# A change to a kernel

A Trainium2 kernel in Tile for eight cores. Each change is traced through the code before it is run; then its result is given, and at the end why.

## The inputs

From the reference program:

~~~python
D_MODEL = 1024
BATCH = 1
SEQ = 1024
DEPTH = 1
CHUNK = 64
N_MEM = 256
MEM_HEADS = 4
MEM_HEAD_DIM = D_MODEL // MEM_HEADS
MIX_WIDTH = D_MODEL
HG_WIDTH = MIX_WIDTH // 2
HG_HEADS = 4
HG_HEAD_DIM = HG_WIDTH // HG_HEADS
SB_WIDTH = MIX_WIDTH - HG_WIDTH
SB_HEADS = 8
SB_HEAD_DIM = SB_WIDTH // SB_HEADS
SB_BLOCK = 128
D_FF = 2816
IN_COLS = 4 * HG_WIDTH + 3 * SB_WIDTH
EPS = 1e-6
kernel_name = "hybrid_hgrn2_stickbreaking_macaron_layer"
_drawn_inputs = setup_float32
def setup_float32(seed: int = 0) -> dict:
    key = jax.random.key(0)
    ks = jax.random.split(key, 24)
    f32 = jnp.float32
    def w(k, shape, fan_in, gain=1.0):
        return (jax.random.normal(k, shape, f32) * (gain * fan_in ** -0.5)).astype(f32)
    def norm_gain(k, shape):
        return (1.0 + 0.02 * jax.random.normal(k, shape, f32)).astype(f32)
    return {
        "x": jax.random.normal(ks[0], (BATCH, SEQ, D_MODEL), f32),
        "mem": jax.random.normal(ks[1], (BATCH, N_MEM, D_MODEL), f32),
        "ffn1_norm": norm_gain(ks[2], (DEPTH, D_MODEL)),
        "ffn1_w_gu": w(ks[3], (DEPTH, D_MODEL, 2 * D_FF), D_MODEL),
        "ffn1_w_down": w(ks[4], (DEPTH, D_FF, D_MODEL), D_FF),
        "mix_norm": norm_gain(ks[5], (DEPTH, D_MODEL)),
        "w_in": w(ks[6], (DEPTH, D_MODEL, IN_COLS), D_MODEL),
        "hg_lb_raw": (0.5 * jax.random.normal(ks[7], (DEPTH + 1, HG_WIDTH), f32)).astype(f32),
        "hg_gnorm": norm_gain(ks[8], (DEPTH, HG_WIDTH)),
        "sb_gnorm": norm_gain(ks[9], (DEPTH, SB_WIDTH)),
        "w_out": w(ks[10], (DEPTH, MIX_WIDTH, D_MODEL), MIX_WIDTH),
        "mem_q_norm": norm_gain(ks[11], (DEPTH, D_MODEL)),
        "mem_kv_norm": norm_gain(ks[12], (DEPTH, D_MODEL)),
        "mem_w_q": w(ks[13], (DEPTH, D_MODEL, D_MODEL), D_MODEL),
        "mem_w_kv": w(ks[14], (DEPTH, D_MODEL, 2 * D_MODEL), D_MODEL),
        "mem_w_o": w(ks[15], (DEPTH, D_MODEL, D_MODEL), D_MODEL),
        "ffn2_norm": norm_gain(ks[16], (DEPTH, D_MODEL)),
        "ffn2_w_gu": w(ks[17], (DEPTH, D_MODEL, 2 * D_FF), D_MODEL),
        "ffn2_w_down": w(ks[18], (DEPTH, D_FF, D_MODEL), D_FF),
        "final_norm": norm_gain(ks[19], (D_MODEL,)),
    }
def setup_float32(seed=0):
    import zlib
    import numpy as np
    out = dict(_drawn_inputs(seed))
    spreads = {}
    factors = {'ffn1_norm': 5.357,
     'mix_norm': 2.816,
     'hg_gnorm': 8.0,
     'sb_gnorm': 14.311,
     'mem_q_norm': 8.0,
     'mem_kv_norm': 8.0,
     'ffn2_norm': 8.0,
     'final_norm': 8.052}
    for name, (base, spread) in spreads.items():
        noise = np.random.default_rng([zlib.crc32(name.encode()), seed]).standard_normal(out[name].shape)
        drawn = base * np.exp(spread * noise) if base else spread * noise
        out[name] = __import__('jax').numpy.asarray(drawn.astype(out[name].dtype))
    for name, factor in factors.items():
        out[name] = (out[name] * factor).astype(out[name].dtype)
    return out
def setup_inputs():
    return {k: jnp.asarray(v).astype(jnp.bfloat16) for k, v in setup_float32(0).items()}
~~~

## The kernel

This version passes the check below. Parts that the changes do not touch are left out, as marked.

~~~python
from concourse import mybir
import concourse.bass as bass
from concourse.masks import make_identity
BF = mybir.dt.bfloat16
F32 = mybir.dt.float32
H = mybir.dt.float16
A = mybir.ActivationFunctionType
ALU = mybir.AluOpType
AX = mybir.AxisListType
ET = mybir.EngineType
ALL = [list(range(8))]
EPS = 1e-6
RC = 63488
R2 = RC + 15872
R3 = R2 + 49152
E0 = 33792
# ... lines 17 to 19 left out
def kernel(tc, ins, outs):
    nc = tc.nc
    with (
        tc.sbuf_pool(name="P", bufs=1) as P,
        tc.sbuf_pool(name="R", bufs=1) as R,
# ... lines 25 to 28 left out
    ):
        body(tc, nc, ins, outs[0], P, R, PSA, PSM, PST)
def body(tc, nc, ins, out, P, R, PSA, PSM, PST):
    V, S, G, T = nc.vector, nc.scalar, nc.gpsimd, nc.tensor
    pid = nc.sync.partition_id()
    flight = []
    def rt(shape, dt, off, name):
        return R.tile(shape, dt, name=name, offset=off)
    def mm():
        return PSM.tile([128, 512], F32, name="mm")
    def acc():
        return PSA.tile([128, 512], F32, name="acc")
    def trp(dt=H):
        return PST.tile([128, 8, 128], dt, name="tr")
    def after(a, b):
# ... lines 44 to 46 left out
    def load(o, i):
        ins_ = nc.sync.dma_start(out=o, in_=i)
        if len(flight) >= IN_FLIGHT:
            after(ins_, flight[-IN_FLIGHT])
        flight.append(ins_)
        return ins_
    def copy(eng, o, i):
        if eng is S:
            S.activation(o, i, A.Copy)
        else:
            eng.tensor_copy(o, i)
    def bc(ap, n):
        return ap.unsqueeze(2).to_broadcast([ap.shape[0], ap.shape[1], n])
    def mid_bc(ap, n, m):
        return ap.unsqueeze(1).to_broadcast([ap.shape[0], n, m])
    def bcast(cc, dst, src, sem, kind="rearrange", pattern="R p S f -> S p R f"):
        cc.remote_dma_broadcast_einops(dst[0:src.shape[0]], src[:], remote_sem=sem, **{kind: pattern})
    r1 = rt([128, 8, 256], H, RC, "r1")
    r2 = rt([128, 8, 96], H, RC + 4096, "r2")
    qT = rt([128, 8, 128], H, RC + 5632, "qT")
    kT = rt([128, 8, 128], H, RC + 7680, "kT")
# ... lines 68 to 70 left out
    ir = rt([128, 8, 64], H, RC + 14848, "ir")
    kva = P.tile([128, 8, 512], H, name="kva")
    osr = P.tile([128, 8, 64], H, name="osr")
    ohr = P.tile([128, 8, 64], H, name="ohr")
    for t_ in (qT, kT):
        G.memset(t_[64:128, :, :], 0.0)
    x3 = ins["x"][0].rearrange("(t p) c -> t p c", p=128)
    xs = [rt([128, 1024], BF, 2048 * t, f"x{t}") for t in range(8)]
    wg1 = rt([128, 8, 704], BF, 32768, "wg1")
    wg1h = wg1[:].bitcast(H)
# ... lines 81 to 87 stand in the diff
        S.dma_start(out=vrow[8 * i + 8:8 * i + 16, :], in_=ins[n][0].rearrange("(k p) -> k p", p=128))
    S.dma_start(out=vrow[40:44, :], in_=ins["sb_gnorm"][0].rearrange("(k p) -> k p", p=128))
    S.dma_start(out=vrow[44:46, :], in_=ins["hg_lb_raw"][:, :])
    for kh in range(2):
# ... lines 92 to 97 stand in the diff
        load(wg1[:, :, 512 + 96 * two:608 + 96 * two], wgv[:, :, two, bass.ds(pid * 96 + 2048, 96)])
    zer = P.tile([128, 128], BF, name="zer")
    V.memset(zer[:], 0.0)
    warm = P.tile([128, 512], BF, name="hT")
    V.memset(warm[:], 0.0)
    def keep_warm(n, rhs):
        ps = mm()
        for _ in range(n):
            T.matmul(ps[:], zer[:], rhs, start=True, stop=True)
    keep_warm(10, warm[:])
    ident = P.tile([128, 128], BF, name="ident")
# ... lines 109 to 114 stand in the diff
    V.memset(epst[:], EPS)
    mhalf = P.tile([128, 8], F32, name="mhalf")
    V.memset(mhalf[:], -0.5)
    def pow_rstd(dst):
        V.tensor_scalar(dst, dst, 1.0 / 1024, EPS, op0=ALU.mult, op1=ALU.add)
        G.tensor_tensor(dst, dst, mhalf[:, 0:dst.shape[1]], op=ALU.pow)
    vps = trp(BF)
    T.transpose(vps[:, 0, 0:8], vrow[0:8, :], ident[0:8, 0:8])
    vt0 = P.tile([128, 8], F32, name="vt0")
    V.tensor_copy(vt0[:], vps[:, 0, 0:8])
    cc1 = tc.collective(replica_groups=ALL,
                        shared_outs=[t[:] for t in (r1, r2, kva, fr, vr, qr, ir, ohr, osr)] + [qT[0:64], kT[0:64]], sems=9)
    with cc1 as cc:
        s_r1, s_r2, s_kv, s_f, s_sb, s_q, s_iv, s_oh, s_os = cc.sems
        ss1 = P.tile([128, 8], F32, name="ss1")
        sqj = P.tile([128, 1024], BF, name="sqj")
        a1 = rt([128, 8, 256], H, 44032, "a1")
        a2 = rt([128, 8, 96], H, 48128, "a2")
        sil = P.tile([128, 512], H, name="sil")
        xT = []
        def prep(t):
            S.activation(sqj[:], xs[t][:], A.Square, accum_out=ss1[:, t:t + 1])
            pow_rstd(ss1[:, t:t + 1])
            xt = rt([128, 8, 128], BF, 16384 + 2048 * t, f"xT{t}")
            ps = trp(BF)
            for k in range(8):
# ... lines 141 to 159 stand in the diff
        mT = [P.tile([128, 8, 128], H, name="xr0"), P.tile([128, 8, 128], H, name="mT1")]
        wd1 = []
        wdv = ins["ffn1_w_down"][0].rearrange("(n two p) c -> n p two c", p=128, two=2)
        for n in range(11):
            w = rt([128, 2, 1024], BF, R2 + 4096 * n, f"wd1_{n}")
            for two in range(2):
                load(w[:, two, :], wdv[n][:, two, :])
            wd1.append(w)
            if n == 1:
                memv = ins["mem"][0].rearrange("(t p) c -> p t c", p=128)
                for t in range(2):
                    load(mem[:, t, :], memv[:, t, :])
            if n == 8:
                xown = rt([128, 1024], BF, 53760, "xown")
                load(xown[:], ins["x"][0][bass.ds(pid * 128, 128), :])
        winv = ins["w_in"][0].rearrange("(k p) c -> p k c", p=128)
        wg_in = {}
        for i, (n, c0) in enumerate((("f", 512), ("sq", 2048), ("sk", 2560), ("q", 0), ("i", 1024), ("sv", 3072), ("g", 1536))):
            w = rt([128, 8, 512], BF, R3 + 8192 * i, f"win_{n}")
            for half in range(4):
                ks = slice(2 * half, 2 * half + 2)
                load(w[:, ks, :], winv[:, ks, c0:c0 + 512])
# ... lines 182 to 196 stand in the diff
                G.affine_select(out=trii[:], in_=trii[:], compare_op=ALU.is_ge, fill=0.0, base=0,
                                pattern=[[-1, 128]], channel_multiplier=1)
                mstr = P.tile([128, 128], H, name="mstr")
                G.memset(mstr[:], 1.0)
                G.affine_select(out=mstr[:], in_=mstr[:], compare_op=ALU.is_gt, fill=0.0, base=0,
                                pattern=[[1, 128]], channel_multiplier=-1)
                mincl = P.tile([128, 128], H, name="mincl")
                G.memset(mincl[:], 1.0)
                G.affine_select(out=mincl[:], in_=mincl[:], compare_op=ALU.is_ge, fill=0.0, base=0,
                                pattern=[[1, 128]], channel_multiplier=-1)
                mneg = P.tile([128, 128], BF, name="mneg")
                G.memset(mneg[:], 0.0)
                G.affine_select(out=mneg[:], in_=mneg[:], compare_op=ALU.is_gt, fill=-1e6, base=0,
                                pattern=[[1, 128]], channel_multiplier=-1)
                mpos = P.tile([128, 128], BF, name="mpos")
                G.memset(mpos[:], 0.0)
                G.affine_select(out=mpos[:], in_=mpos[:], compare_op=ALU.is_gt, fill=1e6, base=0,
                                pattern=[[1, 128]], channel_multiplier=-1)
                vps = trp(BF)
                T.transpose(vps[:, 0, 0:46], vrow[:, :], ident[0:46, 0:46])
                vt = P.tile([128, 46], F32, name="vt")
                V.tensor_copy(vt[:], vps[:, 0, 0:46])
            if t == 3:
                for k in range(8):
                    V.tensor_scalar(wg1h[:, k, 512:704], wg1[:, k, 512:704], vt0[:, k:k + 1], None, op0=ALU.mult)
        for m in range(2):
            S.activation(sqj[:], mem[:, m, :], A.Square, accum_out=ssm[:, m:m + 1])
# ... lines 224 to 230 stand in the diff
        aT = rt([128, 22, 128], H, 57856, "aT")
        r1f = r1[:].rearrange("p r f -> p (r f)")
        r2f = r2[:].rearrange("p r f -> p (r f)")
        def transposes(dst, src, c0, n, eng):
            ps = trp()
            for c in range(n):
# ... lines 237 to 246 stand in the diff
        S.preload_act_table_set("natural_log_exp_and_others")
        lbw = P.tile([128, 8], F32, name="lbw")
        V.tensor_tensor(lbw[:, 0:1], vt[:, 44:45], vt[:, 45:46], op=ALU.subtract)
        V.tensor_scalar(lbw[:, 1:2], lbw[:, 0:1], 40.0, -40.0, op0=ALU.min, op1=ALU.max)
        S.activation(lbw[:, 2:3], lbw[:, 1:2], A.Exp)
# ... lines 252 to 263 stand in the diff
            V.scalar_tensor_tensor(xout[:, sl], y[:], scale, xin[:, sl], op0=ALU.mult, op1=ALU.add)
            S.activation(sqj[:, sl], xout[:, sl], A.Square, accum_out=ssr[:, col + h:col + h + 1])
        def rstd_of(dst, col, pool):
            V.tensor_tensor(dst, ssr[:, col:col + 1], ssr[:, col + 1:col + 2], op=ALU.add)
            if pool:
                pow_rstd(dst)
# ... lines 270 to 302 stand in the diff
        sks = rt([64, 8, 128], H, 36864, "sks")
        vs = rt([128, 8, 64], H, 38912, "vs")
        fs = rt([128, 8, 128], H, 39936, "fs")
        qs = rt([128, 8, 128], H, 41984, "qs")
        is_ = rt([128, 8, 64], H, 44032, "is")
        def proj_hg(psv, dst):
            for d in range(2):
                V.tensor_tensor(dst[:].rearrange("p (h d) t -> p h d t", d=2)[:, :, d, :], psv,
                                mid_bc(rbf[:], 4, 128), op=ALU.mult)
        def proj_sb(psv, dst):
            d4 = dst[:].rearrange("d (c h) t -> d c h t", h=2)
            for hh in range(2):
                p0 = slice(64 * hh, 64 * hh + 64)
                V.tensor_tensor(d4[:, :, hh, :], psv[p0], mid_bc(rbf[p0], 4, 128), op=ALU.mult)
        def proj_N(n, dst):
            ps = mm()
# ... lines 319 to 325 stand in the diff
        proj_hg(pf, fs)
        bcast(cc, fr, fs, s_f)
        proj_sb(col_proj(wg_in["sq"], 0, h2T), sqs)
        bcast(cc, qT, sqs, s_sb)
        proj_sb(col_proj(wg_in["sk"], 0, h2T), sks)
        bcast(cc, kT, sks, s_sb)
        cc.wait_inc(s_f, 16, acquire=[fr[:]])
        e = rt([128, 1024], F32, 18432, "e")
        L1 = rt([128, 1024], F32, 22528, "L1")
# ... lines 335 to 338 left out
        V.tensor_scalar(frf, frf, -1.0, 44.0, op0=ALU.mult, op1=ALU.min)
        S.activation(e[:], frf, A.Exp)
        S.activation(L1[:], e[:], A.Ln, bias=1.0)
        S.activation(L2[:], e[:], A.Ln, scale=lbw[:, 5:6], bias=1.0)
        Lk = rt([128, 1024], F32, 53248, "Lk")
        V.scalar_tensor_tensor(Lk[:], frf, lbw[:, 3:4], L1[:], op0=ALU.subtract, op1=ALU.subtract)
        proj_hg(col_proj(wg_in["q"], 0, h2T), qs)
        bcast(cc, qr, qs, s_q)
        proj_N("i", is_[:].rearrange("p s f -> p (s f)"))
        bcast(cc, ir, is_, s_iv)
        proj_N("sv", vs[:].rearrange("p s f -> p (s f)"))
        bcast(cc, vr, vs, s_iv)
        wkv = rt([128, 8, 2, 128], BF, RC, "wkv")
        wkvv = ins["mem_w_kv"][0].rearrange("(k p) (two c) -> p k two c", p=128, two=2)
        ghg = rt([128, 512], BF, 58880, "ghg")
        load(ghg[:], ins["hg_gnorm"][0].partition_broadcast(128))
        wout = rt([128, 8, 1024], BF, R2, "wout")
        wmq = rt([128, 8, 1024], BF, R2 + 16384, "wmq")
        wmo = rt([128, 8, 1024], BF, R2 + 32768, "wmo")
        for w, n in ((wout, "w_out"), (wmq, "mem_w_q"), (wmo, "mem_w_o")):
            wvw = ins[n][0].rearrange("(k p) c -> p k c", p=128)
            for q in range(8):
                load(w[:, q, :], wvw[:, q, :])
        wg2 = []
        wg2v = ins["ffn2_w_gu"][0].rearrange("(k p) (two b c) -> p k two b c", p=128, two=2, b=8)
        def load_wg2(b):
            w = rt([128, 2, 8, 352], BF, R3 + 11264 * b if b < 5 else 11264 * (b - 5), f"wg2_{b}")
            for two in range(2):
                for kh in range(2):
                    load(w[:, two, 4 * kh:4 * kh + 4, :], wg2v[:, 4 * kh:4 * kh + 4, two, b, :])
            wg2.append(w)
        load_wg2(0)
        for two in range(2):
            load(wkv[:, :, two, :], wkvv[:, :, two, bass.ds(pid * 128, 128)])
        load_wg2(1)
# ... lines 374 to 379 stand in the diff
        mids = B4[:, :, :, 15]
        D = rt([128, 1024], F32, 26624, "D")
        Eq = rt([128, 1024], BF, 45056, "Eq")
        Kb = rt([128, 8, 4, 32], BF, 47104, "Kb")
        Qm = rt([128, 1024], BF, 49152, "Qm")
# ... lines 385 to 411 stand in the diff
            c = 0
            n = (8 - j) * 128
            while c < n:
                w = min(512, n - c)
                pieces.append((j, c, w))
                c += w
        for j, c, w in pieces:
            ps = mm()
            o = off[j] + c
            T.matmul(ps[:, 0:w], kT[:, j, :], qTf[:, j * 128 + c:j * 128 + c + w], start=True, stop=(c > 0),
                     skip_group_check=True)
            if c == 0:
                T.matmul(ps[:, 0:128], ident[:], mneg[:], start=False, stop=True, skip_group_check=True)
            S.activation(sp[:, o:o + w], ps[:, 0:w], A.Softplus, scale=0.125)
            lo = max(c, 128)
            if lo < c + w:
                V.tensor_tensor(sp[:, off[j] + lo:o + w], sp[:, off[j] + lo:o + w],
                                sp[:, off[j + 1] + lo - 128:off[j + 1] + c + w - 128], op=ALU.add)
# ... lines 430 to 440 stand in the diff
            ki = rt([128, 8, i + 1, 32], BF, ko, f"ki{i}")
            eng.tensor_tensor(ki[:], Kb[:, :, 0:i + 1, :],
# ... lines 443 to 449 stand in the diff
        oss = rt([128, 8, 64], H, 30720, "oss")
        ohs = rt([128, 8, 64], H, 31744, "ohs")
        op_ = acc()
        opv = op_[:].rearrange("p (c v) -> p c v", c=8)
        def hg_state():
            ps = trp(BF)
            for c in range(8):
                T.transpose(ps[:, c, :], Ki[3][:, c, :, :].rearrange("p i t -> p (i t)"), ident[:])
            cc.wait_inc(s_q, 16, acquire=[qr[:]])
            V.tensor_copy(KdN[:], ps[:])
            V.tensor_tensor(Qm[:], qrf, Eq[:], op=ALU.mult)
            V.tensor_tensor(Qi[:, 1:8, :, :].rearrange("p c i t -> p (c i) t"),
                            Qm4[:, 1:8, :, :].rearrange("p c i t -> p (c i) t"),
                            bc(fsh[:].rearrange("p c i -> p (c i)"), 32), op=ALU.mult)
        def hg_kv():
            cc.wait_inc(s_iv, 32, acquire=[ir[:], vr[:]])
            kvp = mm()
            kvp3 = kvp[:].rearrange("p (v c) -> p v c", c=8)
            for c in range(8):
                T.matmul(kvp3[:, :, c], KdN[:, c, :], ir[:, c, :], start=True, stop=True, skip_group_check=True)
            V.tensor_tensor_scan(Sal[:].rearrange("p v c -> p (v c)"), dcb[:].rearrange("p v c -> p (v c)"),
                                 kvp[:], 0.0, op0=ALU.mult, op1=ALU.add)
        def hg_att(g):
            ps = mm()
            psv = ps[:].rearrange("p (c t) -> p c t", c=4)
            T.matmul(ps[:], zer[:], Qm[:, 0:512], start=True, stop=False, skip_group_check=True)
            for cc_ in range(4):
                c = 4 * g + cc_
                for i in range(4):
                    n = 32 * (i + 1)
                    T.matmul(psv[0:n, cc_, 32 * i:32 * i + 32],
                             Ki[i][:, c, 0:i + 1, :].rearrange("p i t -> p (i t)"), Qm4[:, c, i, :],
                             start=False, stop=(cc_ == 3 and i == 3), skip_group_check=True)
            V.tensor_tensor(At[:, 4 * g:4 * g + 4, :], psv, mid_bc(mincl[:], 4, 128), op=ALU.mult)
        def hg_out():
            for c in range(8):
                T.matmul(opv[:, c, :], At[:, c, :], ir[:, c, :], start=True, stop=(c == 0))
                if c:
                    T.matmul(opv[:, c, :], Qi[:, c, :, :].rearrange("p i t -> p (i t)"), Sal[:, :, c - 1],
                             start=False, stop=True)
            V.tensor_copy(ohs[:].rearrange("p c v -> p (c v)"), op_[:])
            bcast(cc, ohr, ohs, s_oh)
        ops = acc()
        def sb_weights(j, c, w):
            ps = mm()
            o = off[j] + c
            T.matmul(ps[:, 0:w], kT[:, j, :], qTn[:, j * 128 + c:j * 128 + c + w], start=True, stop=False,
                     skip_group_check=True)
            if c == 0:
                T.matmul(ps[:, 0:128], ident[:], mpos[:], start=False, stop=False, skip_group_check=True)
            lo = max(c, 128)
            if lo < c + w:
                T.matmul(ps[:, lo - c:w], mstr[:], sp[:, off[j + 1] + lo - 128:off[j + 1] + c + w - 128],
                         start=False, stop=False, skip_group_check=True)
            T.matmul(ps[:, 0:w], trii[:], sp[:, o:o + w], start=False, stop=True, skip_group_check=True)
            S.activation(sw[:, o:o + w], ps[:, 0:w], A.Exp, scale=-1.0)
        def sb_values(j):
            for i in range(j, 8):
                o = off[j] + (i - j) * 128
                T.matmul(ops[:, i * 64:(i + 1) * 64], sw[:, o:o + 128], vr[:, j, :], start=(j == 7), stop=(j == 0),
# ... lines 510 to 516 stand in the diff
            elif n == 1:
                S.activation(ge[:], ge[:], A.Ln, bias=1.0)
            else:
                S.activation(gs[:], ge[:], A.Exp, scale=-1.0)
                V.tensor_tensor(gx[:], gx[:], ghg[:], op=ALU.mult)
                V.tensor_tensor(gx[:], gx[:], gs[:], op=ALU.mult)
# ... lines 523 to 528 stand in the diff
                gate(n - 6)
        for j in reversed(range(8)):
            sb_values(j)
        sent = V.tensor_copy(oss[:].rearrange("p c v -> p (c v)"), ops[:])
        after(flight[first], sent)
        bcast(cc, osr, oss, s_os)
        kvs = rt([128, 512], H, 48128, "kvs")
        for n in range(2):
            ps = mm()
            for k in range(8):
                T.matmul(ps[:, 0:128], wkv[:, k, 0, :], mT[n][:, k, :], start=(k == 0), stop=(k == 7))
            S.activation(kvs[:, n * 128:n * 128 + 128], ps[:, 0:128], A.Copy)
            ps = mm()
            for k in range(8):
                T.matmul(ps[:, 0:128], mT[n][:, k, :], wkv[:, k, 1, :], start=(k == 0), stop=(k == 7))
            S.activation(kvs[:, 256 + n * 128:384 + n * 128], ps[:, 0:128], A.Copy)
        bcast(cc, kva, kvs, s_kv, "repeat", "R p f -> S p R f")
        cc.wait_inc(s_oh, 16, acquire=[ohr[:]])
        cc.wait_inc(s_os, 16, acquire=[osr[:]])
        cc.wait_inc(s_kv, 16, acquire=[kva[:]])
    for b in range(5, 8):
        load_wg2(b)
    wd2 = []
    wdv2 = ins["ffn2_w_down"][0].rearrange("(n two p) c -> n p two c", p=128, two=2)
    sqh = rt([128, 512], BF, E0 + 0, "sqh")
# ... lines 554 to 590 stand in the diff
    q2T = rt([128, 8, 128], H, E0 + 6144, "q2T")
    pr = rt([128, 4, 256], H, E0 + 8192, "pr")
    mst = P.tile([128, 12], F32, name="mst")
    pT = rt([128, 8, 128], H, E0 + 10240, "pT")
    o2T = rt([128, 8, 128], H, E0 + 12288, "o2T")
    dgh = P.tile([128, 4, 128], H, name="sil")
    sc = [None] * 4
    def scores(g):
        ps = mm()
        psv = ps[:].rearrange("p (h n) -> p h n", h=2)
        for hh in range(2):
            h = 2 * g + hh
            for dc in range(2):
                T.matmul(psv[:, hh, :], q2T[:, 2 * h + dc, :], kva[:, 2 * h + dc, 0:256], start=(dc == 0), stop=(dc == 1))
            sc[h] = psv[:, hh, :]
    def probs(h):
        mx = mst[:, h:h + 1]
        V.tensor_reduce(mx, sc[h], AX.X, ALU.max)
        V.tensor_scalar(mx, mx, rs3[:], -1.0, op0=ALU.mult, op1=ALU.mult)
        S.activation(pr[:, h, :], sc[h], A.Exp, scale=rs3[:], bias=mx, accum_out=mst[:, 4 + h:5 + h])
    def probs_T(h):
        V.reciprocal(mst[:, 8 + h:9 + h], mst[:, 4 + h:5 + h])
        V.tensor_scalar(dgh[:, h, :], ident_h[:], mst[:, 8 + h:9 + h], None, op0=ALU.mult)
        ps = PST.tile([128, 2, 128], F32, name="tr")
        for n in range(2):
            T.matmul(ps[:, n, :], pr[:, h, n * 128:(n + 1) * 128], dgh[:, h, :], start=True, stop=True)
        return ps
    def values(h):
        ps = mm()
        psv = ps[:, 0:256].rearrange("p (r t) -> p r t", r=2)
        for dc in range(2):
            for n in range(2):
                T.matmul(psv[:, dc, :], kva[:, 2 * h + dc, 256 + n * 128:384 + n * 128], pT[:, 2 * h + n, :],
                         start=(n == 0), stop=(n == 1))
        copy(S, o2T[:, 2 * h:2 * h + 2, :], psv)
# ... lines 626 to 634 stand in the diff
    scores(1)
    probs(0)
    probs(1)
    for h in range(4):
        ps = probs_T(h)
        if h < 2:
            probs(h + 2)
        copy(V, pT[:, 2 * h:2 * h + 2, :], ps[:])
        if h:
            mem_out(h - 1)
        values(h)
    mem_out(3)
    for n in range(11):
        w = rt([128, 2, 1024], BF, R2 + 4096 * n, f"wd2_{n}")
        for two in range(2):
# ... lines 650 to 656 stand in the diff
    gfin = rt([128, 1024], BF, E0 + 27648, "gfin")
    S.dma_start(out=gfin[:], in_=ins["final_norm"][:].partition_broadcast(128))
    af = rt([128, 2816], H, E0 + 14336, "af")
    sil = P.tile([128, 512], H, name="sil")
# ... lines 661 to 671 stand in the diff
            done = ready
        sl = sil[:, 0:352]
# ... lines 674 to 714 stand in the diff
~~~

## The check

Each version is built for the chip and then run in the instruction-level simulator with its race detector on. The run must end, and the outputs must be finite and agree with the reference within bounds. A version can fail by a data race, a semaphore race, a deadlock, NaN or inf, wrong values, a read of memory that it has not written, or a refusal by the build. The simulator fills memory that was never written with NaN and refuses most reads of bytes that still belong to an earlier tile. Tile gives a tile its slot at its first write; tiles of one tag take their slots in the order in which the code first writes them, while other ready work may be reordered; a deadlock over slots is found when the kernel is built.

## Change 1, to the kernel above

~~~diff
--- before.py
+++ after.py
@@ -81,7 +81,6 @@
     wgv = ins["ffn1_w_gu"][0].rearrange("(k p) (two c) -> p k two c", p=128, two=2)
     vrow = rt([46, 128], BF, 55808, "vrow")
     load(xs[0][:], x3[0])
-    load(xs[1][:], x3[1])
     S.dma_start(out=vrow[0:8, :], in_=ins["ffn1_norm"][0].rearrange("(k p) -> k p", p=128))
     S.preload_act_table_set("silu_and_others")
     for i, n in enumerate(("mix_norm", "mem_q_norm", "mem_kv_norm", "ffn2_norm")):
@@ -92,6 +91,8 @@
         ks = slice(4 * kh, 4 * kh + 4)
         for two in range(2):
             load(wg1[:, ks, 256 * two:256 * two + 256], wgv[:, ks, two, bass.ds(pid * 256, 256)])
+        if kh == 0:
+            load(xs[1][:], x3[1])
     for t in range(2, 8):
         load(xs[t][:], x3[t])
     for two in range(2):
@@ -109,6 +110,8 @@
     make_identity(nc, ident[:])
     ident_h = P.tile([128, 128], H, name="ident_h")
     V.tensor_copy(ident_h[:], ident[:])
+    ident2 = P.tile([128, 128], BF, name="ident2")
+    V.tensor_scalar(ident2[:], ident[:], 2.0, None, op0=ALU.mult)
     onesf = P.tile([128, 128], F32, name="onesf")
     V.memset(onesf[:], 1.0)
     epst = P.tile([128, 1], F32, name="epst")
@@ -141,19 +144,19 @@
                 T.transpose(ps[:, k, :], xs[t][:, k * 128:(k + 1) * 128], ident[:])
             copy(V, xt[:], ps[:])
             xT.append(xt)
-        def gate_up(t, a, c0, w):
+        def gate_mm(t, c0, w):
             ps = mm()
             for k in range(8):
                 T.matmul(ps[:, 0:2 * w], xT[t][:, k, :], wg1h[:, k, c0:c0 + 2 * w], start=(k == 0), stop=(k == 7))
             so = (t % 2) * 256
             S.activation(sil[:, so:so + w], ps[:, 0:w], A.Silu, scale=ss1[:, t:t + 1])
+            return ps
+        def gate_mul(t, ps, a, w):
+            so = (t % 2) * 256
             V.scalar_tensor_tensor(a[:, t, :], ps[:, w:2 * w], ss1[:, t:t + 1], sil[:, so:so + w],
                                    op0=ALU.mult, op1=ALU.mult)
         prep(0)
-        for k in range(4):
-            V.tensor_scalar(wg1h[:, k, 0:512], wg1[:, k, 0:512], vt0[:, k:k + 1], None, op0=ALU.mult)
-        prep(1)
-        for k in range(4, 8):
+        for k in range(8):
             V.tensor_scalar(wg1h[:, k, 0:512], wg1[:, k, 0:512], vt0[:, k:k + 1], None, op0=ALU.mult)
         mem = rt([128, 2, 1024], BF, 49664, "mem")
         memh = mem[:].bitcast(H)
@@ -182,15 +185,16 @@
             wg_in[n] = w
         ssm = P.tile([128, 2], F32, name="ssm")
         def mem_T(t):
-            V.tensor_scalar(memh[:, t, :], mem[:, t, :], ssm[:, t:t + 1], None, op0=ALU.mult)
             ps = trp()
             for k in range(8):
                 T.transpose(ps[:, k, :], memh[:, t, k * 128:(k + 1) * 128], ident_h[:])
             V.tensor_tensor(mT[t][:], ps[:], bc(vt[:, 24:32], 128), op=ALU.mult)
         for t in range(8):
-            gate_up(t, a1, 0, 256)
-            if t + 2 < 8:
-                prep(t + 2)
+            ps = gate_mm(t, 0, 256)
+            for t2 in ((1, 2) if t == 0 else (t + 2,)):
+                if t2 < 8:
+                    prep(t2)
+            gate_mul(t, ps, a1, 256)
             if t == 2:
                 trii = P.tile([128, 128], H, name="trii")
                 G.memset(trii[:], 1.0)
@@ -224,7 +228,10 @@
         pow_rstd(ssm[:])
         bcast(cc, r1, a1, s_r1)
         for t in range(8):
-            gate_up(t, a2, 512, 96)
+            gate_mul(t, gate_mm(t, 512, 96), a2, 96)
+            if t == 2:
+                for m in range(2):
+                    V.tensor_scalar(memh[:, m, :], mem[:, m, :], ssm[:, m:m + 1], None, op0=ALU.mult)
             if t in (4, 6):
                 mem_T((t - 4) // 2)
         bcast(cc, r2, a2, s_r2)
@@ -237,10 +244,12 @@
                 T.transpose(ps[:, c, :], src[:, c * 128:(c + 1) * 128], ident_h[:])
             copy(eng, dst[:, c0:c0 + n, :], ps[:, 0:n, :])
         y0, y1 = acc(), acc()
+        def add_in(y, h, eye, x):
+            T.matmul(y[:], eye[:], x[:, h * 512:(h + 1) * 512], start=True, stop=False)
         def down(y, h, lo, hi):
             for c in range(lo, hi):
                 T.matmul(y[:], aT[:, c, :], wd1[c // 2][:, c % 2, h * 512:(h + 1) * 512],
-                         start=(c == 0), stop=(c == 21))
+                         start=False, stop=(c == 21))
         cc.wait_inc(s_r1, 16, acquire=[r1[:]])
         transposes(aT, r1f[:, 0:1024], 0, 8, V)
         transposes(aT, r1f[:, 1024:2048], 8, 8, S)
@@ -252,12 +261,14 @@
         S.activation(lbw[:, 3:4], lbw[:, 2:3], A.Ln, bias=1.0)
         V.tensor_tensor(lbw[:, 4:5], lbw[:, 1:2], lbw[:, 3:4], op=ALU.subtract)
         S.activation(lbw[:, 5:6], lbw[:, 4:5], A.Exp)
-        for h, y in ((0, y0), (1, y1)):
-            down(y, h, 0, 16)
+        add_in(y0, 0, ident2, xown)
+        down(y0, 0, 0, 16)
         cc.wait_inc(s_r2, 16, acquire=[r2[:]])
         transposes(aT, r2f[:, :], 16, 6, V)
-        for h, y in ((0, y0), (1, y1)):
-            down(y, h, 16, 22)
+        add_in(y1, 1, ident2, xown)
+        down(y1, 1, 0, 16)
+        down(y0, 0, 16, 22)
+        down(y1, 1, 16, 22)
         ssr = P.tile([128, 16], F32, name="ssr")
         def residual(h, y, scale, xin, xout, col):
             sl = slice(h * 512, (h + 1) * 512)
@@ -270,33 +281,50 @@
             else:
                 S.activation(dst, dst, A.Ln, scale=1.0 / 1024, bias=epst[:])
                 S.activation(dst, dst, A.Exp, scale=-0.5)
-        def residual_T(y0, y1, scale, xin, xout, col, g0):
-            hT = P.tile([128, 8, 128], H, name="hT")
-            for h, y in ((0, y0), (1, y1)):
-                residual(h, y, scale, xin, xout, col)
-                ps = trp()
-                for c in range(4):
-                    T.transpose(ps[:, c, :], xout[:, (4 * h + c) * 128:(4 * h + c + 1) * 128], ident_h[:])
-                V.tensor_tensor(hT[:, 4 * h:4 * h + 4, :], ps[:, 0:4, :],
-                                bc(vt[:, g0 + 4 * h:g0 + 4 * h + 4], 128), op=ALU.mult)
-            return hT
-        def col_proj(w, c0, hT, after=None):
+        def new_hT():
+            return P.tile([128, 8, 128], H, name="hT")
+        def residual_T(h, y, scale, xout, col, g0, hT):
+            sl = slice(h * 512, (h + 1) * 512)
+            if h == 0:
+                V.tensor_scalar(xout[:, sl], y[:], scale, None, op0=ALU.mult)
+            else:
+                S.activation(xout[:, sl], y[:], A.Copy, scale=scale)
+            ps = trp()
+            for c in range(4):
+                T.transpose(ps[:, c, :], xout[:, (4 * h + c) * 128:(4 * h + c + 1) * 128], ident_h[:])
+            if h == 0:
+                V.tensor_tensor(hT[:, 0:4, :], ps[:, 0:4, :], bc(vt[:, g0:g0 + 4], 128), op=ALU.mult)
+                S.activation(sqj[:, sl], xout[:, sl], A.Square, accum_out=ssr[:, col:col + 1])
+            else:
+                for c in range(4, 6):
+                    S.activation(hT[:, c, :], ps[:, c - 4, :], A.Copy, scale=vt[:, g0 + c:g0 + c + 1])
+                V.tensor_tensor(hT[:, 6:8, :], ps[:, 2:4, :], bc(vt[:, g0 + 6:g0 + 8], 128), op=ALU.mult)
+                S.activation(sqj[:, sl], xout[:, sl], A.Square, accum_out=ssr[:, col + 1:col + 2])
+        def col_proj0(w, c0, hT):
             ps = mm()
             psv = ps[:].rearrange("p (h t) -> p h t", h=4)
             for c in range(4):
                 for k in range(4):
                     T.matmul(psv[:, c, :], w[:, k, c0 + c * 128:c0 + (c + 1) * 128], hT[:, k, :],
                              start=(c == 0 and k == 0), stop=False, skip_group_check=True)
+            return psv
+        def col_proj1(w, c0, hT, psv):
             for c in range(4):
                 for k in range(4, 8):
                     T.matmul(psv[:, c, :], w[:, k, c0 + c * 128:c0 + (c + 1) * 128], hT[:, k, :],
                              start=False, stop=(k == 7), skip_group_check=True)
             return psv
+        def col_proj(w, c0, hT):
+            return col_proj1(w, c0, hT, col_proj0(w, c0, hT))
         x1 = P.tile([128, 1024], H, name="xr1")
-        h2T = residual_T(y0, y1, 0.5, xown, x1, 0, 8)
+        h2T = new_hT()
+        residual_T(0, y0, 0.5, x1, 0, 8, h2T)
+        pf = col_proj0(wg_in["f"], 0, h2T)
+        residual_T(1, y1, 0.5, x1, 0, 8, h2T)
+        col_proj1(wg_in["f"], 0, h2T, pf)
         rs2 = P.tile([128, 1], F32, name="rs2")
         rstd_of(rs2[:], 0, True)
-        dg = P.tile([128, 128], F32, name="dg")
+        dg = rt([128, 128], F32, 56064, "dg")
         V.tensor_scalar(dg[:], ident[:], rs2[:], None, op0=ALU.mult)
         rbf = P.tile([128, 128], F32, name="rbf")
         sqs = rt([64, 8, 128], H, 34816, "sqs")
@@ -319,7 +347,6 @@
             for k in range(8):
                 T.matmul(ps[:], h2T[:, k, :], wg_in[n][:, k, :], start=(k == 0), stop=(k == 7))
             S.activation(dst, ps[:], A.Copy, scale=rs2[:])
-        pf = col_proj(wg_in["f"], 0, h2T)
         rbp = mm()
         T.matmul(rbp[:, 0:128], onesf[:], dg[:], start=True, stop=True)
         S.activation(rbf[:], rbp[:, 0:128], A.Copy)
@@ -374,6 +401,9 @@
         first = len(flight)
         for b in range(2, 5):
             load_wg2(b)
+        cc.wait_inc(s_sb, 32, acquire=[qT[0:64], kT[0:64]])
+        qTn = rt([128, 1024], H, 34816, "qTn")
+        qTf = qT[:].rearrange("p r t -> p (r t)")
         V.tensor_tensor_scan(B[:], L2[:], L1[:], 0.0, op0=ALU.add, op1=ALU.subtract)
         Bs = B[:].rearrange("p (n t) -> p n t", t=32)
         B4 = B[:].rearrange("p (c i t) -> p c i t", c=8, i=4)
@@ -385,27 +415,24 @@
         Qi = rt([128, 8, 4, 32], BF, 51200, "Qi")
         V.tensor_tensor(D[:].rearrange("p (n t) -> p n t", t=32), Bs, Bs[:, :, 15:16].to_broadcast([128, 32, 32]),
                         op=ALU.subtract)
-        V.tensor_tensor(Lk[:], Lk[:], D[:], op=ALU.subtract)
+        G.tensor_scalar(qTn[:], qTf, -0.125, None, op0=ALU.mult)
         ww = P.tile([128, 8, 4, 4], F32, name="ww")
         wwh = P.tile([128, 8, 4, 4], BF, name="wwh")
         fsc = P.tile([128, 7, 4], F32, name="fsc")
         fsh = P.tile([128, 7, 4], BF, name="fsh")
         dcy = P.tile([128, 8], F32, name="dcy")
-        V.tensor_tensor(ww[:], mids.unsqueeze(3).to_broadcast([128, 8, 4, 4]),
+        G.tensor_tensor(ww[:], mids.unsqueeze(3).to_broadcast([128, 8, 4, 4]),
                         mids.unsqueeze(2).to_broadcast([128, 8, 4, 4]), op=ALU.subtract)
-        V.tensor_scalar(ww[:], ww[:], 0.0, None, op0=ALU.min)
-        V.tensor_tensor(fsc[:], B4[:, 1:8, :, 15], B4[:, 0:7, 3, 15:16].to_broadcast([128, 7, 4]), op=ALU.subtract)
+        G.tensor_scalar(ww[:], ww[:], 0.0, None, op0=ALU.min)
+        G.tensor_tensor(fsc[:], B4[:, 1:8, :, 15], B4[:, 0:7, 3, 15:16].to_broadcast([128, 7, 4]), op=ALU.subtract)
         V.memset(dcy[:, 0:1], 0.0)
-        cc.wait_inc(s_sb, 32, acquire=[qT[0:64], kT[0:64]])
+        G.tensor_tensor(Lk[:], Lk[:], D[:], op=ALU.subtract)
         off = [0]
         for j in range(8):
             off.append(off[-1] + (8 - j) * 128)
         off.append(off[-1])
         sp = rt([128, 4608], H, 0, "sp")
         sw = rt([128, 4608], H, 9216, "sw")
-        qTn = rt([128, 1024], H, 32768, "qTn")
-        qTf = qT[:].rearrange("p r t -> p (r t)")
-        G.tensor_scalar(qTn[:], qTf, -0.125, None, op0=ALU.mult)
         S.preload_act_table_set("softplus")
         pieces = []
         for j in reversed(range(8)):
@@ -430,11 +457,17 @@
         S.preload_act_table_set("natural_log_exp_and_others")
         S.activation(wwh[:], ww[:], A.Exp)
         S.activation(Kb[:].rearrange("p c i t -> p (c i t)"), Lk[:], A.Exp)
-        S.activation(Eq[:], D[:], A.Exp)
-        S.activation(fsh[:], fsc[:], A.Exp)
-        S.activation(dcy[:, 1:8], fsc[:, :, 3], A.Exp)
         gx = rt([128, 512], H, 57856, "gx")
-        proj_N("g", gx[:])
+        psg = mm()
+        for k in range(8):
+            T.matmul(psg[:], h2T[:, k, :], wg_in["g"][:, k, :], start=(k == 0), stop=(k == 7))
+        def hg_exps():
+            S.activation(Eq[:], D[:], A.Exp)
+            S.activation(fsh[:], fsc[:], A.Exp)
+            S.activation(dcy[:, 1:8], fsc[:, :, 3], A.Exp)
+            G.tensor_copy(dcb[:], mid_bc(dcy[:], 64, 8))
+            S.activation(gx[:], psg[:], A.Copy, scale=rs2[:])
+            V.tensor_scalar(ge[:], gx[:], -1.0, 44.0, op0=ALU.mult, op1=ALU.min)
         Qm4 = Qm[:].rearrange("p (c i t) -> p c i t", c=8, i=4)
         Ki = [Kb, None, None, None]
         for i, ko, eng in ((3, 53248, V), (1, 55296, G), (2, 56320, G)):
@@ -443,7 +476,6 @@
                               wwh[:, :, i, 0:i + 1].unsqueeze(3).to_broadcast([128, 8, i + 1, 32]), op=ALU.mult)
             Ki[i] = ki
         dcb = rt([128, 64, 8], F32, 20480, "dcb")
-        G.tensor_copy(dcb[:], mid_bc(dcy[:], 64, 8))
         KdN = rt([128, 8, 128], BF, 18432, "KdN")
         Sal = rt([128, 64, 8], BF, 22528, "Sal")
         At = rt([128, 8, 128], H, 23552, "At")
@@ -510,7 +542,6 @@
                          skip_group_check=True)
         ge = rt([128, 512], F32, 59904, "ge")
         gs = rt([128, 512], H, 61952, "gs")
-        V.tensor_scalar(ge[:], gx[:], -1.0, 44.0, op0=ALU.mult, op1=ALU.min)
         def gate(n):
             if n == 0:
                 S.activation(ge[:], ge[:], A.Exp)
@@ -523,6 +554,8 @@
         hg_steps = {3: hg_state, 5: hg_kv, 6: lambda: hg_att(0), 7: lambda: hg_att(1), 9: hg_out}
         for n, (j, c, w) in enumerate(pieces):
             sb_weights(j, c, w)
+            if n == 1:
+                hg_exps()
             if n in hg_steps:
                 hg_steps[n]()
             if 6 <= n < 9:
@@ -554,37 +587,49 @@
     on = rt([128, 1024], H, E0 + 2048, "on")
     oT = rt([128, 8, 128], H, E0 + 4096, "oT")
     hst = P.tile([128, 12], F32, name="hst")
-    def head_norm(src, nh, hd, c0, dst, gate=None):
-        f = src[:].rearrange("p r v -> p (r v)")
-        V.tensor_tensor(sqh[:], f, f, op=ALU.mult)
-        st = hst[:, c0:c0 + nh]
-        V.tensor_reduce(st, sqh[:].rearrange("p (h d) -> p h d", h=nh), AX.X, ALU.add)
-        if gate is not None:
-            V.tensor_tensor(gate, f, gate, op=ALU.mult)
-            f = gate
+    def head_rstd(st, hd):
         S.activation(st, st, A.Ln, scale=1.0 / hd, bias=epst[:])
         S.activation(st, st, A.Exp, scale=-0.5)
+    def head_scale(dst, f, st, nh):
         V.tensor_tensor(dst.rearrange("p (h d) -> p h d", h=nh), f.rearrange("p (h d) -> p h d", h=nh),
-                        bc(st, hd), op=ALU.mult)
+                        bc(st, 512 // nh), op=ALU.mult)
     y0, y1 = acc(), acc()
-    def w_out(lo, hi):
-        for h, y in ((0, y0), (1, y1)):
-            for c in range(lo, hi):
-                T.matmul(y[:], oT[:, c, :], wout[:, c, h * 512:(h + 1) * 512], start=(c == 0), stop=(c == 7))
-    head_norm(ohr, 4, 128, 8, on[:, 0:512], gx[:])
-    ps = trp()
+    def w_out(y, h, lo, hi):
+        for c in range(lo, hi):
+            T.matmul(y[:], oT[:, c, :], wout[:, c, h * 512:(h + 1) * 512], start=False, stop=(c == 7))
+    oh = ohr[:].rearrange("p r v -> p (r v)")
+    of = osr[:].rearrange("p r v -> p (r v)")
+    keep_warm(6, wout[:, 0, 0:512])
+    add_in(y0, 0, ident_h, x1)
+    add_in(y1, 1, ident_h, x1)
+    for h in range(4):
+        S.activation(sqj[:, h * 128:(h + 1) * 128], oh[:, h * 128:(h + 1) * 128], A.Square,
+                     accum_out=hst[:, 8 + h:9 + h])
+    V.tensor_tensor(gx[:], oh, gx[:], op=ALU.mult)
+    head_rstd(hst[:, 8:12], 128)
+    head_scale(on[:, 0:512], gx[:], hst[:, 8:12], 4)
+    psh = trp()
     for c in range(4):
-        T.transpose(ps[:, c, :], on[:, c * 128:(c + 1) * 128], ident_h[:])
-    V.tensor_copy(oT[:, 0:4, :], ps[:, 0:4, :])
-    w_out(0, 4)
-    head_norm(osr, 8, 64, 0, on[:, 512:1024])
+        T.transpose(psh[:, c, :], on[:, c * 128:(c + 1) * 128], ident_h[:])
+    V.tensor_tensor(sqh[:], of, of, op=ALU.mult)
+    V.tensor_copy(oT[:, 0:4, :], psh[:, 0:4, :])
+    V.tensor_reduce(hst[:, 0:8], sqh[:].rearrange("p (h d) -> p h d", h=8), AX.X, ALU.add)
+    head_rstd(hst[:, 0:8], 64)
+    w_out(y0, 0, 0, 4)
+    w_out(y1, 1, 0, 4)
+    head_scale(on[:, 512:1024], of, hst[:, 0:8], 8)
     ps = trp()
     for c in range(4):
         T.transpose(ps[:, c, :], on[:, 512 + c * 128:640 + c * 128], ident_h[:])
     V.tensor_tensor(oT[:, 4:8, :], ps[:, 0:4, :], bc(vt[:, 40:44], 128), op=ALU.mult)
-    w_out(4, 8)
+    w_out(y0, 0, 4, 8)
+    w_out(y1, 1, 4, 8)
     x2 = P.tile([128, 1024], H, name="xr0")
-    h3T = residual_T(y0, y1, 1.0, x1, x2, 2, 16)
+    h3T = new_hT()
+    residual_T(0, y0, 1.0, x2, 2, 16, h3T)
+    pq0 = col_proj0(wmq, 0, h3T)
+    residual_T(1, y1, 1.0, x2, 2, 16, h3T)
+    col_proj1(wmq, 0, h3T, pq0)
     rs3 = P.tile([128, 1], F32, name="rs3")
     rstd_of(rs3[:], 2, False)
     V.tensor_scalar(rs3[:], rs3[:], 0.0625, None, op0=ALU.mult)
@@ -626,9 +671,11 @@
     def mem_out(h):
         for half, y in ((0, y0), (1, y1)):
             for c in (2 * h, 2 * h + 1):
-                T.matmul(y[:], o2T[:, c, :], wmo[:, c, half * 512:(half + 1) * 512], start=(c == 0), stop=(c == 7))
+                T.matmul(y[:], o2T[:, c, :], wmo[:, c, half * 512:(half + 1) * 512], start=False, stop=(c == 7))
     y0, y1 = acc(), acc()
-    copy(V, q2T[:, 0:4, :], col_proj(wmq, 0, h3T))
+    for h, y in ((0, y0), (1, y1)):
+        add_in(y, h, ident_h, x2)
+    copy(V, q2T[:, 0:4, :], pq0)
     psv = col_proj(wmq, 512, h3T)
     copy(S, q2T[:, 4:8, :], psv)
     scores(0)
@@ -650,7 +697,15 @@
             load(w[:, two, :], wdv2[n][:, two, :])
         wd2.append(w)
     x3_ = P.tile([128, 1024], H, name="xr1")
-    h4T = residual_T(y0, y1, 1.0, x2, x3_, 4, 32)
+    h4T = new_hT()
+    def gu2(p_, two, b, ks):
+        for k in ks:
+            T.matmul(p_[:, 0:352], h4T[:, k, :], wg2[b][:, two, k, :], start=(k == 0), stop=(k == 7))
+    residual_T(0, y0, 1.0, x3_, 4, 32, h4T)
+    pg, pu = mm(), mm()
+    gu2(pg, 0, 0, range(4))
+    gu2(pu, 1, 0, range(4))
+    residual_T(1, y1, 1.0, x3_, 4, 32, h4T)
     S.preload_act_table_set("silu_and_others")
     rs4 = P.tile([128, 1], F32, name="rs4")
     rstd_of(rs4[:], 4, True)
@@ -661,11 +716,10 @@
     aT2 = rt([128, 22, 128], H, E0 + 19968, "aT2")
     done = 0
     for b in range(8):
-        pg = mm()
-        pu = mm()
-        for two, p_ in ((0, pg), (1, pu)):
-            for k in range(8):
-                T.matmul(p_[:, 0:352], h4T[:, k, :], wg2[b][:, two, k, :], start=(k == 0), stop=(k == 7))
+        if b:
+            pg, pu = mm(), mm()
+        gu2(pg, 0, b, range(0 if b else 4, 8))
+        gu2(pu, 1, b, range(0 if b else 4, 8))
         ready = 352 * b // 128
         if ready > done:
             transposes(aT2, af[:, done * 128:ready * 128], done, ready - done, V)
@@ -674,41 +728,34 @@
         S.activation(sl, pg[:, 0:352], A.Silu, scale=rs4[:])
         V.scalar_tensor_tensor(af[:, b * 352:(b + 1) * 352], pu[:, 0:352], rs4[:], sl,
                                op0=ALU.mult, op1=ALU.mult)
-    y0, y1 = acc(), acc()
-    def down2(y, h, lo, hi):
-        for c in range(lo, hi):
-            T.matmul(y[:], aT2[:, c, :], wd2[c // 2][:, c % 2, h * 512:(h + 1) * 512],
-                     start=(c == 0), stop=(c == 21))
     x4 = rt([128, 1024], F32, E0 + 0, "x4")
-    u0 = rt([128, 512], H, E0 + 4096, "u0")
-    u1 = rt([128, 514], BF, E0 + 5120, "u1")
-    ya0 = rt([128, 8, 512], H, R3, "ya0")
-    ya1 = rt([128, 8, 514], BF, R3 + 8192, "ya1")
-    yn = rt([128, 8, 512], BF, R3 + 16416, "yn")
+    u = rt([128, 1024], H, E0 + 4096, "u")
+    yall = rt([128, 8, 1024], H, R3, "yall")
+    yn = rt([128, 8, 1024], BF, R3 + 16384, "yn")
     rs5 = P.tile([128, 1], F32, name="rs5")
-    with tc.collective(replica_groups=ALL, shared_outs=[ya0[:], ya1[:]], sems=2) as cc:
-        s_y0, s_y1 = cc.sems
-        down2(y0, 0, 0, 19)
-        transposes(aT2, af[:, 19 * 128:22 * 128], 19, 3, V)
-        down2(y0, 0, 19, 22)
-        residual(0, y0, 0.5, x3_, x4, 6)
-        V.tensor_tensor(u0[:], x4[:, 0:512], gfin[:, 0:512], op=ALU.mult)
-        bcast(cc, ya0, u0, s_y0, "repeat", "R p f -> S p R f")
-        down2(y1, 1, 0, 22)
-        residual(1, y1, 0.5, x3_, x4, 6)
-        rstd_of(rs5[:], 6, True)
-        V.scalar_tensor_tensor(u1[:, 0:512], x4[:, 512:1024], rs5[:], gfin[:, 512:1024], op0=ALU.mult, op1=ALU.mult)
-        V.tensor_copy(u1[:, 512:513], rs5[:])
-        V.tensor_tensor(u1[:, 513:514], rs5[:], u1[:, 512:513], op=ALU.subtract)
-        bcast(cc, ya1, u1, s_y1, "repeat", "R p f -> S p R f")
-        cc.wait_inc(s_y0, 16, acquire=[ya0[:]])
-        cc.wait_inc(s_y1, 16, acquire=[ya1[:]])
+    rs5a = P.tile([128, 8, 1], F32, name="rs5a")
+    pieces = ((0, 512), (512, 896), (896, 1024))
+    with tc.collective(replica_groups=ALL, shared_outs=[yall[:], rs5a[:]], sems=2) as cc:
+        s_y, s_rs = cc.sems
+        for n, (lo, hi) in enumerate(pieces):
+            y = acc()
+            for c in range(22):
+                T.matmul(y[:, 0:hi - lo], aT2[:, c, :], wd2[c // 2][:, c % 2, lo:hi], start=(c == 0), stop=(c == 21))
+                if n == 0 and c == 18:
+                    transposes(aT2, af[:, 19 * 128:22 * 128], 19, 3, V)
+            V.scalar_tensor_tensor(x4[:, lo:hi], y[:, 0:hi - lo], 0.5, x3_[:, lo:hi], op0=ALU.mult, op1=ALU.add)
+            S.activation(sqj[:, lo:hi], x4[:, lo:hi], A.Square, accum_out=ssr[:, 6 + n:7 + n])
+            if n == 1:
+                V.tensor_tensor(ssr[:, 6:7], ssr[:, 6:7], ssr[:, 7:8], op=ALU.add)
+            V.tensor_tensor(u[:, lo:hi], x4[:, lo:hi], gfin[:, lo:hi], op=ALU.mult)
+            cc.remote_dma_broadcast_einops(yall[:, :, lo:hi], u[:, lo:hi], remote_sem=s_y,
+                                           repeat="R p f -> S p R f")
+        V.tensor_tensor(rs5[:], ssr[:, 6:7], ssr[:, 8:9], op=ALU.add)
+        pow_rstd(rs5[:])
+        bcast(cc, rs5a, rs5, s_rs, "repeat", "R p f -> S p R f")
+        cc.wait_inc(s_y, 48, acquire=[yall[:]])
+        cc.wait_inc(s_rs, 16, acquire=[rs5a[:]])
     ov = out[0].rearrange("(r p) c -> p r c", p=128)
-    for q in range(2):
-        nc.sync.dma_start(out=ov[:, 4 * q:4 * q + 4, 512:1024], in_=ya1[:, 4 * q:4 * q + 4, 0:512])
-    rsr = P.tile([128, 8], F32, name="rsr")
-    V.tensor_tensor(rsr[:], ya1[:, :, 512], ya1[:, :, 513], op=ALU.add)
     for r in range(8):
-        V.tensor_scalar(yn[:, r, :], ya0[:, r, :], rsr[:, r:r + 1], None, op0=ALU.mult)
-        if r % 4 == 3:
-            nc.sync.dma_start(out=ov[:, r - 3:r + 1, 0:512], in_=yn[:, r - 3:r + 1, :])
+        V.tensor_scalar(yn[:, r, :], yall[:, r, :], rs5a[:, r, :], None, op0=ALU.mult)
+        nc.sync.dma_start(out=ov[:, r, :], in_=yn[:, r, :])
~~~

### Trace

1. The hunks, in order.
 - `load(xs[1])` moves behind the first `wg1` half.
 - `ident2` (BF, 256 bytes, pool P) is added.
 - `gate_up` splits into `gate_mm`/`gate_mul` (tag `mm`, `sil`), and `prep(1)` moves into the loop.
 - The `memh` scaling moves into the second t loop.
 - `add_in` puts the residual into the `acc` banks; `down`, `w_out` and `mem_out` lose their start.
 - `residual_T` goes per half and `col_proj` splits in two.
 - `dg` moves from P to R offset 56064.
 - The `s_sb` wait moves up, `qTn` moves to 34816, and four vector operations go to GpSimd.
 - `hg_exps` defers the exponentials, `dcb`, `gx` and `ge`.
 - The head norms are rewritten, and `gu2` splits by k.
 - The tail uses `yall`, `rs5a`, three pieces, and `s_y` waited at 48.

2. FFN1 loop. Trip t=0: `gate_mm(0)`, `prep(1)`, `prep(2)`, `gate_mul(0)`. Trip 1: `gate_mm(1)` reads `xT[1]` and `ss1[:,1]`, both written in trip 0; then `prep(3)`. Trip 5 runs `prep(7)`; trips 6 and 7 prepare nothing. `sil` alternates columns 0 and 256, and `gate_mul(t)` reads the half that `gate_mm(t)` wrote. One `mm` tile is held over `prep`, which takes no `mm` tile. All eight k of `wg1h` columns 0..511 are scaled before trip 0, and 512..703 at t==3, before the second loop.

3. Does `mem_T` read unscaled or unwritten bytes? `pow_rstd(ssm[:])` comes before the second loop. At t==2 both `memh[:, m, :]` are written, and `mem_T` runs at 4 and 6. Closed.

4. Are the sums right once `down` has `start=False` everywhere? `add_in(y0, 0, ident2, xown)` has `start=True` over all 512 columns and precedes `down(y0, 0, 0, 16)`; `y1` gets its own before its first `down`. The PSUM page says a first matmul clears the bits of its bank and quadrants and overwrites, and later ones add. So y = 2x + down, and `residual_T` with 0.5 gives x + 0.5·down. `ident2` and `xown` are both BF. In the other two sections `ident_h` and `x1`/`x2` are both H, scale 1.0, which matches. The final `stop` is on c==21 or c==7, the last issued for each.

5. Slots of P's single-buffer tags. `xr1`: `x1` is last read by the `add_in` before `w_out`, ahead of `x3_`'s first write. `xr0`: `mT[0]` is last read for `kvs`, then `x2` is written; `x2` is last read by `add_in` before `mem_out`. `hT`: `warm`, `h2T` (last read by `psg`), `h3T` (last read by `col_proj(wmq, 512)`), `h4T`, each first written after the former's last read. No cycle appears.

6. Halves of `residual_T`. h=0 fills `hT[:, 0:4]`, and `col_proj0` reads k 0..3. h=1 fills c=4,5 on ScalarE and 6,7 on VectorE, and `col_proj1` reads 4..7. Two engines read one transpose bank: the tile's bank dependency orders them. `col_proj0` starts only at c==0,k==0; the remaining columns find cleared bits and overwrite. `pf` is one live `mm` tile and no other matmul enters that bank. `rs2` adds `ssr` columns 0 and 1, both written.

7. `dg` spans 56064..56576. `vrow` ends at 55808+256 = 56064, `xown` ends at 55808, `aT` begins at 57856. `Lk` (53248..57344) covers it, but `rbp`, the only reader of `dg`, is earlier in the code and does not depend on `Lk`. Closed.

8. Is `qTn` placed over live data? 34816..36864 is exactly `sqs` (8·128·2 = 2048 bytes), the source of a broadcast. Receiving 32 on `s_sb` does not prove that this core's own send has been read. The tile's release does: `qTn`'s first write waits for the accessors of `sqs`, the broadcast included. `is_` at 44032 over `a1`, also a broadcast source, rests on the same release rule.
 Could GpSimd lock itself? `qTn` is now issued before `ww` and `fsc`, which read `B`. The line placing `B` is left out. Of the printed tiles, only `sqs` occupies the new range, and its send needs nothing from later GpSimd work.

9. GpSimd operands: `ww`, `fsc`, `Lk`, `D`, `B`, `qTf` are all SBUF, none PSUM. `ww` gets the difference and then min 0 on the same engine, with Tile's wait between; `wwh` is taken later. `Lk` receives the subtraction before the `Kb` exponential.

10. Are the deferred names bound and written before use? `hg_exps` runs at n==1. `dcb`, `ge` and `psg` are bound before that loop. `Eq` and `fsh` are first read in `hg_state` (n==3), `dcb` in `hg_kv` (n==5), `ge` in `gate(0)` (n==6), and `gx` in `gate(2)`. `psg` is held while n=0 and n=1 each take an `mm` tile; the n=0 tile is freed by its own Exp, so two slots suffice. The pool sizes are left out, but the old `pf`/`rbp` pair already needed two live `mm` tiles.

11. Head norms. `hst[:, 8:12]` comes from four Squares and `hst[:, 0:8]` from the reduce: disjoint. Four heads give 512//4 = 128, eight give 64. `oT[:, 0:4]` is filled before `w_out(…, 0, 4)`, and 4..7 before the second pair. `keep_warm` writes a bank of its own, which nothing reads.

12. `gu2`: at b=0, k 0..3 of each half run before `residual_T(1)`, then 4..7; for b=1..7, k 0..7 into new tiles. `start` is only at k==0. At b=7, 352·7//128 = 19, so chunks 0..18 are transposed; 19..21 follow after c==18 of piece 0, before c==19 reads them.

13. Tail. The pieces are 512, 384 and 128 wide. The third `acc` tile needs a slot freed by the first piece's reader, which needs nothing later. `ssr`: column 6 += 7 at n=1, then 6+8: all three squares counted. Each broadcast is worth 16 in this code, so three give 48 on `s_y` and one gives 16 on `s_rs`. Might partial counts pass the wait? It asks for the total of all broadcasts, so none can be missing.
 `yall` is 8·1024·2 = 16384 bytes at R3, and `yn` starts at R3+16384; they touch without overlapping. The earlier `wg2` tiles there are read before the tail matmuls. `u` ends at E0+6144 and `x4` at E0+4096.

14. Final scale: `rs5a[:, r, :]` is a [128,1] fp32 scalar written by sender r, `yall[:, r, :]` by the same sender, and `ov[:, r, :]` is rows 128r onwards. `u` is fp16 for all columns, as `u0` was for half.

15. No fault is found. The riskiest new access is `qTn` over the broadcast source `sqs`, closed by the release of `sqs`, on which `is_` over `a1` also rests. The unseen line for `B` and the four-byte broadcast of `rs5` remain as smaller doubt. The forecast is a pass.

Verdict before the run: it passes the check (chance of passing: 81 in 100).

### Result

The version passed the check.

## Why change 1 passed

A near version deadlocked:

~~~text
concourse.bass_interp.DeadlockException: Deadlock detected!
Tile qTn_990 (needed by I-998, InstTensorScalarPtr from kernel.py::418) is waiting for a slot of tag 'offset=32768 bytes=2048 bufs=1 align_bytes=32' of pool 'R' (bufs=1); live tiles on the bytes of that tag's free slots: B_867.
If tiles on the same bytes must be live at the same time, give one of them other bytes, for example with offset= or a larger ring window.
Core 0, ins I-975, InstDMACopy from kernel.py::48 deadlocked waiting for instruction I-1289, InstTensorCopy from kernel.py::565 to complete in instruction I-975
[cut]
~~~

From that version to this one:

~~~diff
--- before.py
+++ after.py
@@ -403,5 +403,5 @@
             load_wg2(b)
         cc.wait_inc(s_sb, 32, acquire=[qT[0:64], kT[0:64]])
-        qTn = rt([128, 1024], H, 32768, "qTn")
+        qTn = rt([128, 1024], H, 34816, "qTn")
         qTf = qT[:].rearrange("p r t -> p (r t)")
         V.tensor_tensor_scan(B[:], L2[:], L1[:], 0.0, op0=ALU.add, op1=ALU.subtract)
~~~

The place most easily broken is where `qTn` sits once its write, which was already on GpSimd, stands there ahead of work that reads `B`. After the change the Pool order is `G.tensor_scalar(qTn[:], qTf, -0.125, ...)`, then `G.tensor_tensor(ww[:], mids...)`, the `min` on `ww`, the one operation on `fsc` and the one on `Lk`. `mids` is a slice of `B4`, a view of `B`, and `fsc` is computed from `B4`, so `B` stays live until the Pool instructions that read `mids` and `B4` have run.

The line that keeps this sound is `qTn = rt([128, 1024], H, 34816, "qTn")`. Its 2048 bytes, 34816 to 36864, are those of `sqs`, whose last use is `bcast(cc, qT, sqs, s_sb)`, which needs no later Pool work.

The near version differs only in offset 32768. Its message says that `qTn_990` waits for a slot and that the live tile there is `B_867`. The write of `qTn` then waits for `B` to be released, while readers of `B` stand behind it on Pool: a cycle. The rule, that a tile's first write waits for the release of the tiles written earlier on its bytes, comes from the message. The base kernel also used 32768, but there `ww` and `fsc` were on VectorE and preceded `qTn` in the code, so no reader of `B` stood behind it on Pool.

On a chip. No chip run of this version is shown, and a pass in the simulator leaves that open.

The trace in hindsight. The forecast was right. Step 8 decided it: it asked whether GpSimd could lock itself through `ww` and `fsc`, which read `B`, and answered by the bytes of `sqs`. The line placing `B` is left out, so "only `sqs` occupies the new range" rested on printed tiles alone; the pass settles that doubt, and the message puts `B` on the bytes at 32768.

Step 13's "Each broadcast is worth 16 in this code, so three give 48" holds: 8 senders add 2 each, and 16·3 = 48. The doubt over the small broadcast of `rs5` is settled for the simulator by the pass. Step 10 rested on pool sizes that are left out.

Two clauses are false as worded, though neither changes a conclusion. Step 8 says that of the printed tiles only `sqs` occupies the new range: `wg1` (32768 to 44032) covers it too, but `sqs` is already laid over `wg1`, and later tiles such as `on` come back to it after `qTn`. Step 10 says that `gx` is first read in `gate(2)`: `hg_exps` itself reads it, in `V.tensor_scalar(ge[:], gx[:], ...)`, directly after writing it.

To carry over. When an instruction that first writes a tile at a fixed offset moves ahead of others on the same engine, check that no tile still live on those bytes has its remaining readers behind it in that queue.
